# A change to a kernel

A Trainium2 kernel in raw Bass. Each change is traced through the code before it is run; then its result is given, and at the end why.

## The inputs

From the reference program:

~~~python
D_MODEL = 1024
BATCH = 1
SEQ = 128
DEPTH = 2
DEC_BATCH = 1
DEC_SEQ = 512
PAST_LEN = 128
GRID_W = 64
RMS_EPS = 1e-6
LN_EPS = 1e-5
N_MOD = 6
N_BRANCH = 3
RW_HEADS = 8
RW_HEAD_DIM = 64
RW_WIDTH = RW_HEADS * RW_HEAD_DIM
RW_LORA_W = 64
RW_LORA_A = 64
RW_LORA_G = 128
RW_GN_EPS = 64e-5
RW_SIZES = (RW_WIDTH, RW_WIDTH, RW_WIDTH, RW_LORA_W, RW_LORA_W, RW_LORA_A, RW_LORA_A, RW_LORA_G)
RW_COLS = sum(RW_SIZES)
CONV_WIDTH = 512
CONV_KERNEL = 31
ATT_HEADS = 8
ATT_KV_HEADS = 2
ATT_GROUP = ATT_HEADS // ATT_KV_HEADS
HEAD_DIM = 64
ROT_HALF = HEAD_DIM // 2
ROPE_THETA = 10000.0
Q_BLOCK = 128
PEER_HEADS = 8
PEER_N_KEYS = 128
PEER_N_EXPERTS = PEER_N_KEYS * PEER_N_KEYS
PEER_KEY_DIM = 128
PEER_HALF = PEER_KEY_DIM // 2
PEER_TOPK = 16
PEER_CHUNK = 128
IN_SIZES = (RW_COLS, 2 * CONV_WIDTH, ATT_HEADS * HEAD_DIM, ATT_KV_HEADS * HEAD_DIM, ATT_KV_HEADS * HEAD_DIM, N_BRANCH * D_MODEL)
IN_COLS = sum(IN_SIZES)
~~~

The reference program's inputs, by name, type and shape:

~~~text
x_prompt: float32 [1, 128, 1024]
x_sample: float32 [1, 512, 1024]
c: float32 [1, 1024]
cache_k: float32 [1, 2, 128, 2, 64]
cache_v: float32 [1, 2, 128, 2, 64]
state_wkv: float32 [1, 2, 2, 8, 64, 64]
c_ctx: float32 [1024]
w_mod: float32 [2, 1024, 6144]
b_mod: float32 [2, 6144]
w_in: float32 [2, 1024, 6784]
shift_mu_prev: float32 [2, 1920]
shift_mu_next: float32 [2, 1920]
rw_w0: float32 [2, 2, 512]
rw_w2: float32 [2, 2, 64, 512]
rw_a0: float32 [2, 2, 512]
rw_a2: float32 [2, 2, 64, 512]
rw_g2: float32 [2, 128, 512]
rw_k_k: float32 [2, 512]
rw_k_a: float32 [2, 512]
rw_r_k: float32 [2, 512]
rw_gn_w: float32 [2, 512]
rw_gn_b: float32 [2, 512]
w_out_rwkv: float32 [2, 512, 1024]
conv_w: float32 [2, 31, 512]
conv_b: float32 [2, 512]
conv_ln_w: float32 [2, 512]
conv_ln_b: float32 [2, 512]
w_out_conv: float32 [2, 512, 1024]
q_norm: float32 [2, 64]
k_norm: float32 [2, 64]
w_out_attn: float32 [2, 512, 1024]
w_o: float32 [2, 1024, 1024]
peer_wq: float32 [2, 1024, 1024]
peer_keys: float32 [2, 8, 2, 128, 64]
peer_u: float32 [2, 16384, 1024]
peer_v: float32 [2, 16384, 1024]
~~~

## The kernel

This version passes the check below. Parts that the changes do not touch are left out, as marked.

~~~python
from contextlib import ExitStack
import numpy as np
import concourse.bass as bass
from concourse import mybir
F32 = mybir.dt.float32
U32 = mybir.dt.uint32
ALU = mybir.AluOpType
ACT = mybir.ActivationFunctionType
AX = mybir.AxisListType.X
ds = bass.ds
P = 128
D = 1024
KD = D // P
DEPTH = 2
CTX, LAT = 128, 512
NTOK = CTX + LAT
TILES = NTOK // P
NMOD = 6
W = 512
HD = 64
HEADS = 8
PAIRS = HEADS // 2
# ... lines 23 to 30 left out
EXPERTS, KEYS, TOPK = 16384, 128, 16
# ... lines 32 to 40 left out
PROJECTED = ((COL_CONV, 512), (COL_CONV + 512, 512), (0, 512), (512, 512), (1024, 512), (COL_Q, 512), (COL_KV, 256), (COL_LORA, 384))
# ... lines 42 to 45 left out
    def __init__(self, engine, semaphore, base=0):
        self.engine, self.semaphore, self.base, self.n = engine, semaphore, base, 0
# ... lines 48 to 55 left out
class Marks:
    def __init__(self, *names):
        self.names = names
    def after(self, name, turn=0):
        return turn * len(self.names) + self.names.index(name) + 1
    def all(self, turns):
        return turns * len(self.names)
# ... lines 63 to 82 left out
def modulation_load(sp, t, s, layer, chunks, weights, bias, q):
# ... lines 84 to 89 left out
    sp.dma_start(bias[q % n][:, :], t.dram["b_mod"][layer, 0:1, c * 512:(c + 1) * 512]).then_inc(loaded[q % n], 16)
def modulation_product(nc, pe, t, s, chunks, weights, bias, q):
# ... lines 92 to 99 left out
    nc.tensor.matmul(out, t.ones[0:1, 0:2], bias[q % n][0:1, :], start=False, stop=True).then_inc(s["mod_product"], 1)
# ... lines 101 to 111 left out
def modulation_copy(nc, act, t, s, rows, q):
# ... lines 113 to 115 left out
    nc.scalar.copy(rows[q % 2][0:2, :], t.bank[4 + q % 2][0:2, :]).then_inc(s["mod_copied"], 1)
def modulation_store(nc, act, t, s, chunks, q):
    act.wait_ge(s["mod_spread"], q + 1)
    which, half = chunks[q] // 2, chunks[q] % 2
    if modulation_is_gate(chunks[q]):
        for c in range(2):
            nc.scalar.copy(t.gate_rows[:, which // 3, c, half * 512:half * 512 + 512], t.bank[6 + c]).then_inc(s["mod_stored"], 1)
    else:
        columns = t.bank[6][:, 0:8].rearrange("p (j c) -> p j c", c=2)
        target = t.mod[:, chunks[q] * 4:chunks[q] * 4 + 4, :]
        if which in (1, 4):
            nc.scalar.activation(target, columns, ACT.Identity, bias=t.ones[:, 0:1]).then_inc(s["mod_stored"], 1)
        else:
            nc.scalar.copy(target, columns).then_inc(s["mod_stored"], 1)
def modulation_stage(nc, t, s, before, layer):
    chunks = range(4)
    with ExitStack() as mem:
        weights = [mem.enter_context(nc.sbuf_tensor(f"modulation_weights{b}", [P, KD, 512], F32)) for b in range(4)]
        bias = [mem.enter_context(nc.sbuf_tensor(f"modulation_bias{b}", [1, 512], F32)) for b in range(4)]
        rows = [mem.enter_context(nc.sbuf_tensor(f"modulation_rows{b}", [2, 512], F32)) for b in range(2)]
# ... lines 136 to 167 left out
def norm_stage(nc, t, s, before, which, layer):
    with ExitStack() as mem:
        square = mem.enter_context(nc.sbuf_tensor(f"square{which}", [P, D], F32))
        total = mem.enter_context(nc.sbuf_tensor(f"square_sum{which}", [P, TILES], F32))
        root = mem.enter_context(nc.sbuf_tensor(f"rms_root{which}", [P, TILES], F32))
        inverse = mem.enter_context(nc.sbuf_tensor(f"rms_inverse{which}", [P, TILES], F32))
        normed = [mem.enter_context(nc.sbuf_tensor(f"normed{which}_{b}", [P, D], F32)) for b in range(2)]
        turned = t.bank[0:4]
# ... lines 176 to 184 left out
        if not which:
            @block.sync
            def _(sp):
                for c in range(2):
                    at, m = PROJECTED[c]
# ... lines 190 to 196 left out
        def _(act):
            for i in range(TILES):
                if i:
                    act.wait_ge(s["squared"], i)
                nc.scalar.activation(square[:, :], t.x[:, i, :], ACT.Square, accum_out=total[:, i:i + 1]).then_inc(s["squared"], 1)
            act.wait_ge(s["mean"], 1)
            nc.scalar.activation(root[:, :], total[:, :], ACT.Sqrt).then_inc(s["root"], 1)
            for i in range(TILES):
                act.wait_ge(s["turned"], 2 * i + 2)
                for k in range(4):
                    last = nc.scalar.activation(t.h[:, 4 + k, i * P:(i + 1) * P], turned[2 * (i % 2) + 1][:, k * P:(k + 1) * P],
                                                ACT.Identity, bias=t.mod[:, which * KD + 4 + k, min(i, 1):min(i, 1) + 1],
                                                scale=t.mod[:, (which + 1) * KD + 4 + k, min(i, 1):min(i, 1) + 1])
# ... lines 210 to 212 left out
        def _(pe):
            for i in range(TILES):
                pe.wait_ge(s["normed"], i + 1)
                for half in range(2):
# ... lines 217 to 221 left out
                    last.then_inc(s["turned"], 1)
        @block.vector
        def _(dve):
            dve.wait_ge(s["squared"], TILES)
            nc.vector.tensor_scalar(total[:, :], total[:, :], 1.0 / D, RMS_EPS, ALU.mult, ALU.add).then_inc(s["mean"], 1)
            dve.wait_ge(s["root"], 1)
            nc.vector.reciprocal(inverse[:, :], root[:, :]).then_inc(s["inverse"], 1)
            dve.wait_ge(s["inverse"], 1)
            def modulate(i):
                dve.wait_ge(s["turned"], 2 * i + 1)
# ... lines 232 to 236 left out
            for i in range(TILES):
                if i >= 2:
                    dve.wait_ge(s["turned"], 2 * (i - 1))
# ... lines 240 to 246 left out
def project_stage(nc, t, s, before, layer):
    BANKS = 6
    with ExitStack() as mem:
        def sbuf(name, *shape):
            return mem.enter_context(nc.sbuf_tensor("conv_" + name, [P, *shape], F32))
# ... lines 252 to 254 left out
        taps, rows = sbuf("taps", 4, TAPS), sbuf("rows", 3, 4)
        acc = sbuf("acc", 4, CONV_SPAN)
        variance, inverse = sbuf("variance", NTOK), sbuf("inverse", NTOK)
# ... lines 258 to 261 left out
        CONV_A, CONV_GATE, RKV, LORA = 0, 1, 2, 7
        chunks = PROJECTED
        units = [(c, j, g) for c in (CONV_A, CONV_GATE) for j in range(4) for g in range(2)]
# ... lines 265 to 330 left out
        def _(pe):
            def means():
                pe.wait_ge(s["convolved"], 4 * TAPS)
                for g in range(2):
                    at, m = span(g)
# ... lines 336 to 363 left out
        def _(act):
            for n in range(VECTORS, len(units)):
# ... lines 366 to 372 left out
                if n == first_lora + 5:
                    act.wait_ge(s["scaled"], 4)
# ... lines 375 to 379 left out
                if units[n][0] == CONV_GATE:
                    nc.scalar.activation(target(n), t.bank[n % BANKS][:, 0:width(n)], ACT.Sigmoid).then_inc(s["scalar_emptied"], 1)
                else:
                    nc.scalar.copy(target(n), t.bank[n % BANKS][:, 0:width(n)]).then_inc(s["scalar_emptied"], 1)
            act.wait_ge(s["scalar_emptied"], len(units) - VECTORS)
        @block.vector
        def _(dve):
            for at in (0, CTX + 1, LORA_W - 1):
                nc.vector.memset(t.lora[:, :, at:at + 1], 0.0).then_inc(s["padded"], 1)
            for at in (0, HALF_TAPS + CTX, CONV_W - HALF_TAPS):
                nc.vector.memset(t.conv_in[:, :, at:at + HALF_TAPS], 0.0).then_inc(s["padded"], 1)
# ... lines 391 to 397 left out
            for j in range(4):
                for g, (lo, m) in enumerate(GROUPS):
# ... lines 400 to 408 left out
            for g, (lo, m) in enumerate(GROUPS):
                dve.wait_ge(s["mean"], g + 1)
                at, _ = span(g)
                nc.vector.scalar_tensor_tensor(out=centred[:, :, lo:lo + m], in0=stat_bank[g][:, 0:m].unsqueeze(1).to_broadcast([P, 4, m]),
                                               scalar=-1.0 / W, in1=acc[:, :, at:at + m], op0=ALU.mult, op1=ALU.add).then_inc(s["centred"], 1)
            for g, (lo, m) in enumerate(GROUPS):
                dve.wait_ge(s["variance"], g + 1)
                nc.vector.tensor_scalar(variance[:, lo:lo + m], stat_bank[g][:, 0:m], 1.0 / W, LN_EPS, ALU.mult, ALU.add
# ... lines 417 to 419 left out
            done.step(nc.vector.reciprocal(inverse[:, :], variance[:, :]))
            done.step(nc.vector.tensor_tensor(centred[:, :, :], centred[:, :, :], inverse[:, :].unsqueeze(1).to_broadcast([P, 4, NTOK]), ALU.mult))
            for j in range(4):
                nc.vector.tensor_scalar(centred[:, j, :], centred[:, j, :], rows[:, 1, j:j + 1], rows[:, 2, j:j + 1], ALU.mult, ALU.add
                                        ).then_inc(s["scaled"], 1)
            dve.wait_ge(s["scaled"], 4)
            dve.wait_ge(s["sigmoid"], 1)
            done.step(nc.vector.tensor_tensor(t.y_conv[:, :, :], centred[:, :, :], square[:, :, :], ALU.mult))
PROJECT = ("loaded0", "loaded1", "product", "scalar_emptied", "vector_emptied", "zeroed", "zero_stored",
           "stored0", "stored1", "stored2", "stored3", "gated", "padded", "taps_loaded", "convolved", "mean", "squared", "variance",
           "centred", "with_eps", "root", "scaled", "sigmoid", "vector_steps")
def qk_stage(nc, t, s, before, layer):
    with ExitStack() as mem:
        def sbuf(name, *shape):
            return mem.enter_context(nc.sbuf_tensor("qk_" + name, [P, *shape], F32))
        square = t.inputs_ahead[:, 0:TILES * 640].rearrange("p (t n) -> p t n", t=TILES)
        total, root, inverse = (sbuf(n, TILES * 10) for n in ("total", "root", "inverse"))
        gain, rope = sbuf("gain", 640), sbuf("rope", 4, 2, HD)
        rotated = sbuf("rotated", 640)
        keys = sbuf("keys", TILES + 1, 2, P)
        block = mem.enter_context(nc.Block())
        gate_rows, gate_banks, gate_bank = t.y_rw, t.bank[6:8], t.bank[5]
# ... lines 442 to 444 left out
        def _(sp):
# ... lines 446 to 451 left out
            sp.dma_start(keys[:, TILES, 0, :], t.dram["cache_k"][layer, :, :]).then_inc(s["cache_loaded"], 16)
# ... lines 453 to 465 left out
        def _(act):
            nc.scalar.activation(square[:, :, :], t.qkv[:, :, 0:640], ACT.Square).then_inc(s["squared"], 1)
            act.wait_ge(s["vector_steps"], 2)
            nc.scalar.activation(root[:, :], total[:, :], ACT.Sqrt).then_inc(s["root"], 1)
            for b in range(2):
                act.wait_ge(s["gate_product"], b + 1)
                nc.scalar.copy(gate_rows[:, b, CTX:NTOK], gate_banks[b][:, :]).then_inc(s["gate_emptied"], 1)
            for i in range(TILES + 1):
                act.wait_ge(s["turned"], i + 1)
                nc.scalar.copy(t.keys[:, :, i * P:(i + 1) * P],
                               t.bank[i % 2][:, 0:2 * P].rearrange("p (v n) -> p v n", v=2)).then_inc(s["copied"], 1)
                if i < TILES:
                    act.wait_ge(s["q_turned"], i + 1)
                    nc.scalar.copy(t.q_turned[:, :, i * P:(i + 1) * P], t.bank[2 + i % 2].rearrange("p (j n) -> p j n", j=PAIRS)).then_inc(s["q_copied"], 1)
                if i == 0:
                    act.wait_ge(s["gate_product"], 3)
                    nc.scalar.copy(gate_rows[:, 0:2, 0:CTX], gate_bank[:, 0:2 * P].rearrange("p (b n) -> p b n", b=2)).then_inc(s["gate_emptied"], 1)
            act.wait_ge(s["copied"], TILES + 1)
# ... lines 484 to 486 left out
        def _(pe):
# ... lines 488 to 493 left out
            for b in range(2):
                lo, m = GROUPS[0]
                for k in range(KD):
                    last = nc.tensor.matmul(gate_bank[:, b * P:(b + 1) * P], t.gate_weights[:, b, k, :], t.h[:, k, lo:lo + m], start=(k == 0), stop=(k == KD - 1))
            last.then_inc(s["gate_product"], 1)
            for i in range(TILES + 1):
                pe.wait_ge(s["keys_ready"], 3 * (i + 1) if i < TILES else 3 * TILES + 2)
                if i >= 2:
                    pe.wait_ge(s["copied"], i - 1)
                for v in range(2):
                    last = nc.tensor.transpose(t.bank[i % 2][:, v * P:(v + 1) * P], keys[:, i, v, :], t.ident[:, :])
                last.then_inc(s["turned"], 1)
                if i < TILES:
                    if i >= 2:
                        pe.wait_ge(s["q_copied"], i - 1)
                    for j in range(PAIRS):
                        last = nc.tensor.transpose(t.bank[2 + i % 2][:, j * P:(j + 1) * P], t.qkv[:, i, j * P:(j + 1) * P], t.ident[:, :])
                    last.then_inc(s["q_turned"], 1)
        @block.vector
        def _(dve):
            done = Steps(dve, s["vector_steps"])
            groups = total[:, :].rearrange("p (t g) -> p t g", t=TILES)
            dve.wait_ge(s["squared"], 1)
            done.step(nc.vector.tensor_reduce(groups, square[:, :, :].rearrange("p t (g e) -> p t g e", e=HD), AX, ALU.add))
            done.step(nc.vector.tensor_scalar(total[:, :], total[:, :], 1.0 / HD, RMS_EPS, ALU.mult, ALU.add))
            dve.wait_ge(s["root"], 1)
            done.step(nc.vector.reciprocal(inverse[:, :], root[:, :]))
            all_heads = t.qkv[:, :, 0:640].rearrange("p t (g e) -> p t g e", e=HD)
            done.step(nc.vector.tensor_tensor(all_heads, all_heads, inverse[:, :].rearrange("p (t g) -> p t g", t=TILES).unsqueeze(3)
                                              .to_broadcast([P, TILES, 10, HD]), ALU.mult))
            dve.wait_ge(s["loaded"], 48)
            done.step(nc.vector.tensor_tensor(t.qkv[:, :, 0:640], t.qkv[:, :, 0:640],
                                              gain[:, :].unsqueeze(1).to_broadcast([P, TILES, 640]), ALU.mult))
            dve.wait_ge(s["cache_loaded"], 16)
            for i in range(TILES + 1):
                if 0 < i < TILES:
                    x = t.qkv[:, i, 0:640]
                    halves = x.rearrange("p (g h c e) -> p g h c e", g=10, h=2, c=2)
                    out = rotated[:, :].rearrange("p (g h c e) -> p g h c e", g=10, h=2, c=2)
                    sin = rope[:, i - 1, 1, :].rearrange("p (h c e) -> p h c e", h=2, c=2)
                    for c in range(2):
                        done.step(nc.vector.tensor_tensor(out[:, :, :, c, :], halves[:, :, :, 1 - c, :],
                                                          sin[:, :, c, :].unsqueeze(1).to_broadcast([P, 10, 2, 16]), ALU.mult))
                    done.step(nc.vector.tensor_tensor(heads(x), heads(x), rope[:, i - 1, 0, :].unsqueeze(1).to_broadcast([P, 10, HD]), ALU.mult))
                    done.step(nc.vector.tensor_tensor(x, x, rotated[:, :], ALU.add))
                if i < TILES:
                    nc.vector.tensor_copy(keys[:, i, 0, :], t.qkv[:, i, 512:640]).then_inc(s["keys_ready"], 1)
                    own = t.qkv[:, i, 512:640]
                else:
                    own = keys[:, i, 0, :]
                for v in range(2):
                    nc.vector.tensor_copy(keys[:, i, 1, v * HD:(v + 1) * HD], own[:, (1 - v) * HD:(2 - v) * HD]).then_inc(s["keys_ready"], 1)
            dve.wait_ge(s["keys_ready"], 3 * TILES + 2)
QK = ("gate_first", "gate_loaded", "gate_product", "gate_emptied", "gate_stored", "q_turned", "q_copied", "loaded", "cache_loaded", "stored", "squared", "root", "turned", "copied", "keys_ready", "vector_steps")
# ... lines 548 to 582 stand in the diff
            first = 2 * (i + 1)
            if h < 6:
                b = first + h // 3
                return [(gate_bank[:, 0:LAT], b % GATE_PLACES, k, GROUPS[1]) for k in range(KD)[h % 3 * 3:h % 3 * 3 + 3]]
            return [(gate_bank[:, (h - 6) * P:(h - 5) * P], (first + h - 6) % GATE_PLACES, k, GROUPS[0]) for k in range(KD)]
        @block.sync
        def _(sp):
            sp.dma_start(mu_lora[:, :, :], t.dram["mu_lora"][layer, :, :, :]).then_inc(s["mu_loaded"], 16)
            sp.dma_start(t.mu[:, :, :], t.dram["mu_rows"][layer, :, :].partition_broadcast(P)).then_inc(s["mu_rows_loaded"], 16)
            sp.dma_start(t.gate_weights[:, 0:2, :, :].rearrange("p b k n -> p b (k n)"),
                         t.dram["w_gate"][layer, GATE_PLACES:GATE_PLACES + 2, :, :, :].rearrange("b p k n -> p b (k n)")).then_inc(s["gate_loaded"], 16)
            for i in range(TILES):
                sp.wait_ge(s["gate_emptied"], 3 * (i + 1))
                pair, slot = i + 1, (i + 1) % 2
                sp.dma_start(t.dram["gate_scratch"][2 * pair:2 * pair + 2, :, :].rearrange("b p n -> p b n"), gate_rows[:, slot * 2:slot * 2 + 2, :]
                             ).then_inc(gate_stored[slot], 16)
            sp.wait_ge(s["mu_rows_loaded"], 16)
            sp.wait_ge(gate_stored[0], 32)
            sp.wait_ge(gate_stored[1], 48)
        @block.gpsimd
        def _(pool):
# ... lines 604 to 635 stand in the diff
                    pe.wait_ge(s["gate_emptied"], 3 * i + h // 3)
                for out, place, k, (lo, m) in gate_part(i, h):
# ... lines 638 to 668 stand in the diff
                out = t.lora_mixed[:, j, lo:lo + m]
                shifted.step(nc.vector.tensor_scalar(out, t.lora[:, j, at:at + m], mu_lora_own[:, j:j + 1], None, ALU.mult))
# ... lines 671 to 699 stand in the diff
        def _(act):
            def empty_gates(i, n):
                act.wait_ge(s["gate_product"], 3 * i + n + 1)
                if n == 0 and i >= 2:
                    act.wait_ge(gate_stored[(i + 1) % 2], 16 * (i // 2))
                slot = (i + 1) % 2 * 2
                if n < 2:
                    nc.scalar.copy(gate_rows[:, slot + n, CTX:NTOK], gate_bank[:, 0:LAT]).then_inc(s["gate_emptied"], 1)
# ... lines 708 to 730 stand in the diff
RW_BLOCKS = 12
def rwkv_inputs_stage(nc, t, s, before, layer):
    VECTOR = Marks("own", "from_prev", "from_next", "shift_sum", "z", "kk", "rk", "rk_row", "kk_sum", "kk_eps", "a0", "a1", "w0", "w1",
                   "rk_sum", "bonus", "kk_inverse", "kk_done", *[f"{n}{d}" for d in range(2) for n in ("removal", "factor", "key")])
    SCALAR = Marks("kk_square", "kk_root", "a0", "a1", "gate", "decay_sigmoid0", "decay_sigmoid1", "decay0", "decay1")
    W0, A0, K_K, K_A, R_K = 0, 2, 4, 5, 6
    with ExitStack() as mem:
        def sbuf(name, *shape):
            return mem.enter_context(nc.sbuf_tensor("rw_in_" + name, [P, *shape], F32))
        rows, mu = sbuf("rows", 7, W), t.mu
        mu_own = sbuf("mu_own", 3 * W)
        w2, a2, g2 = sbuf("w2", W), sbuf("a2", W), sbuf("g2", W)
        lora = t.lora_mixed
        cur, prev, following = sbuf("cur", 3 * W), sbuf("prev", 3 * W), sbuf("next", 3 * W)
        z = sbuf("z", 4, W)
        extra = sbuf("extra", 2, W)
        per = [sbuf(f"direction{d}", 3, W) for d in range(2)]
        square, rk, a = sbuf("square", W), sbuf("rk", W), sbuf("a", 2, W)
        total, root, inverse, dot = (sbuf(n, HEADS) for n in ("total", "root", "inverse", "dot"))
        lora_tile = sbuf("lora_tile", 3, P)
        gate_weights = [sbuf(f"gate_weights{b}", KD, P) for b in range(2)]
        gate_rows = t.y_rw
        GATES_HERE = GATE_BLOCKS - GATES_BESIDE_ATTENTION
        block = mem.enter_context(nc.Block())
        gate_loaded = (s["gate_loaded0"], s["gate_loaded1"])
        gate_stored = (s["gate_stored0"], s["gate_stored1"], s["gate_stored2"], s["gate_stored3"])
        stores = (s["z_stored"], s["extra_stored"], s["per0_stored"], s["per1_stored"])
        @block.sync
        def _(sp):
            def load(i):
                for k, buffer in enumerate((prev, cur, following)):
                    sp.dma_start(buffer[:, :], t.dram["rkv_scratch"][ds(i * CORE_ROWS + k, P), :]).then_inc(s["tile_loaded"], 16)
            def store(i):
                at = ds(i * P, P)
                sp.wait_ge(s["vector"], VECTOR.after("kk_done", i))
                sp.sem_inc(s["loads_allowed"], 1)
                sp.dma_start(t.dram["rw_scratch"][at, 0:4, :], z[:, :, :]).then_inc(stores[0], 16)
                for d in range(2):
                    sp.wait_ge(s["vector"], VECTOR.after(f"key{d}", i))
                    sp.sem_inc(s["loads_allowed"], 1)
                    sp.wait_ge(s["scalar"], SCALAR.after(f"decay{d}", i))
                    sp.sem_inc(s["loads_allowed"], 1)
                    sp.dma_start(t.dram["rw_scratch"][at, 6 + 3 * d:9 + 3 * d, :], per[d][:, :, :]).then_inc(stores[2 + d], 16)
                sp.wait_ge(s["scalar"], SCALAR.after("gate", i))
                sp.sem_inc(s["loads_allowed"], 1)
                sp.dma_start(t.dram["rw_scratch"][at, 4:6, :], extra[:, :, :]).then_inc(stores[1], 16)
# ... lines 777 to 780 left out
            with sp.Fori(1, TILES) as i:
                sp.wait_ge(s["vector"], VECTOR.after("z", i - 1))
# ... lines 783 to 807 left out
        def _(pe):
# ... lines 809 to 816 left out
            def products(i):
                pe.wait_ge(s["lora_taken"], i + 1)
                if i:
                    pe.wait_ge(s["vector"], VECTOR.after("w1", i - 1))
                    pe.wait_ge(s["scalar"], SCALAR.after("gate", i - 1))
# ... lines 822 to 839 left out
        def _(act):
# ... lines 841 to 843 left out
            def empty(b):
# ... lines 845 to 847 left out
                nc.scalar.copy(gate_rows[:, b % 4, CTX:NTOK], t.bank[5 + b % 2][:, 0:LAT])
                nc.scalar.copy(gate_rows[:, b % 4, 0:CTX], t.bank[7][:, 0:CTX]).then_inc(s["gate_emptied"], 1)
            nc.scalar.copy(lora_tile[:, :, :], lora[:, :, 0:P]).then_inc(s["lora_taken"], 1)
            for i in range(TILES):
                empty(2 * i)
                act.wait_ge(s["vector"], VECTOR.after("kk", i))
                nc.scalar.activation(square[:, :], z[:, 3, :], ACT.Square).then_inc(s["scalar"], 1)
                act.wait_ge(s["vector"], VECTOR.after("kk_eps", i))
                nc.scalar.activation(root[:, :], total[:, :], ACT.Sqrt).then_inc(s["scalar"], 1)
                if i + 1 < TILES:
                    act.wait_ge(s["products"], i + 1)
                    nc.scalar.copy(lora_tile[:, :, :], lora[:, :, (i + 1) * P:(i + 2) * P]).then_inc(s["lora_taken"], 1)
                for d in range(2):
                    act.wait_ge(s["vector"], VECTOR.after(f"a{d}", i))
# ... lines 862 to 865 left out
                nc.scalar.copy(extra[:, 1, :], t.bank[4][:, :]).then_inc(s["scalar"], 1)
                empty(2 * i + 1)
                for d in range(2):
                    act.wait_ge(s["vector"], VECTOR.after(f"w{d}", i))
                    nc.scalar.activation(per[d][:, 0, :], per[d][:, 0, :], ACT.Sigmoid).then_inc(s["scalar"], 1)
                for d in range(2):
                    act.wait_ge(s["scalar"], SCALAR.after(f"decay_sigmoid{d}", i))
# ... lines 873 to 876 left out
        def _(dve):
# ... lines 878 to 882 left out
            def spread(ap):
                return ap.unsqueeze(2).to_broadcast([P, HEADS, HD])
            def tile(i, repeated):
                done = Steps(dve, s["vector"], i * len(VECTOR.names))
# ... lines 887 to 902 left out
                dve.wait_ge(s["scalar"], SCALAR.after("kk_square", i))
                done.step(v.tensor_reduce(total[:, :], heads(square[:, :]), AX, ALU.add))
                done.step(v.tensor_scalar(total[:, :], total[:, :], KK_EPS, None, ALU.add))
# ... lines 906 to 916 left out
                dve.wait_ge(s["scalar"], SCALAR.after("kk_root", i))
                done.step(v.reciprocal(inverse[:, :], root[:, :]))
                done.step(v.tensor_tensor(heads(kk), heads(kk), spread(inverse[:, :]), ALU.mult))
                for d in range(2):
                    dve.wait_ge(s["scalar"], SCALAR.after(f"a{d}", i))
# ... lines 922 to 929 left out
def wkv_stage(nc, t, s, before, layer):
    QUADS = 2
# ... lines 932 to 934 left out
    HB = P // 2
    BLOCKS = (slice(0, HB), slice(HB, P))
    FIRST, SECOND = (BLOCKS[0], BLOCKS[1]), (BLOCKS[1], BLOCKS[0])
    with ExitStack() as mem:
        def sbuf(name, *shape):
            return mem.enter_context(nc.sbuf_tensor("wkv_" + name, [P, *shape], F32))
# ... lines 941 to 948 left out
        turned = [both(f"turned{q}", 2, 4, P) for q in range(QUADS)]
        scale = [both(f"scale{b}", PAIRS, 2) for b in range(2)]
        state, first_state, start = both("state", PAIRS, HD), both("first_state", PAIRS, HD), both("start", PAIRS, P)
        inverse = [both(f"inverse{b}", 2, 4, HB) for b in range(2)]
# ... lines 953 to 1022 left out
        def _(pe):
# ... lines 1024 to 1037 left out
            def turn(n, half, d):
                i, p = n // 2, n % 2 * 2 + half
                if half:
                    if n:
                        wait("rhs_copied", d, n)
                else:
                    wait("factored", d, i + 1)
                    wait("scale_done", d, i + 1)
                    if n > 1:
                        wait("state_done", d, n - 1)
                    elif n:
                        wait("inv_ready", d, 1)
                for j in range(4):
                    source = query[d][:, j, :] if j < 2 else key[i % 2][d][:, j - 2, :]
                    last = nc.tensor.transpose(pass_bank(d, 1 - half)[:, j * P:(j + 1) * P], source[:, p * P:(p + 1) * P], t.ident[:, :])
                last.then_inc(signal("turned", d), 1)
# ... lines 1054 to 1197 left out
        def _(act):
            def wait(name, d, n):
                act.wait_ge(signal(name, d), n)
            def exponentials(i, d):
                wait("summed", d, i + 1)
                nc.scalar.activation(query[d][:, 1, :], pass_bank(d, 0), ACT.Exp)
                nc.scalar.activation(key[i % 2][d][:, 0, :], pass_bank(d, 0), ACT.Exp, scale=-1.0).then_inc(signal("sum_read", d), 1)
                wait("before_done", d, i + 1)
                nc.scalar.activation(query[d][:, 0, :], query[d][:, 0, :], ACT.Exp).then_inc(signal("exps_done", d), 1)
# ... lines 1207 to 1210 left out
            def copy_turned(n, half, d):
                wait("turned", d, 2 * n + half + 1)
                nc.scalar.copy(turned[n % 2][d][:, half, :, :], pass_bank(d, 1 - half).rearrange("p (j n) -> p j n", j=4)).then_inc(signal("turn_copied", d), 1)
            def copy_right_side(n, d):
                wait("rhs", d, n + 1)
                nc.scalar.copy(rhs[d][:, :, :], heads(pass_bank(d, 0)[:, 0:4 * HD])).then_inc(signal("rhs_copied", d), 1)
            def copy_first(n, d):
                wait("u_first", d, n + 1)
                nc.scalar.copy(u[d][FIRST[d], :, :], heads(pass_bank(d, 0)[FIRST[d], 0:4 * HD])).then_inc(signal("u_first_copied", d), 1)
            def copy_second(n, d):
                wait("u", d, n + 1)
                nc.scalar.copy(u[d][SECOND[d], :, :], heads(pass_bank(d, 0)[SECOND[d], 0:4 * HD])).then_inc(signal("u_copied", d), 1)
            def copy_out(n, d):
# ... lines 1224 to 1226 left out
                nc.scalar.copy(out[n % 2][d][:, :], pass_bank(d, 1)[:, 0:4 * HD]).then_inc(signal("out_copied", d), 1)
# ... lines 1228 to 1254 left out
        def _(dve):
# ... lines 1256 to 1264 left out
            def factors(i, d):
                wait("exps_done", d, i + 1)
                keys = key[i % 2][d]
# ... lines 1268 to 1270 left out
                v.tensor_tensor(keys[:, 0, :], keys[:, 0, :], own[d][:, 1, :], ALU.mult).then_inc(signal("factored", d), 1)
# ... lines 1272 to 1277 left out
            def begin_inverse(n):
                for d in range(2):
                    wait("masked", d, 4 * n + 4)
                    for rows in BLOCKS:
                        v.tensor_tensor(inverse[n % 2][d][rows, 1, :, :], gram[d][n % 2][rows, :, 0, rows],
                                        block_masks[d][rows, 0, :].unsqueeze(1).to_broadcast([HB, 4, HB]), ALU.mult).then_inc(signal("paired", d), 1)
                for d in range(2):
                    wait("side", d, n + 1)
                    v.tensor_tensor(inverse[n % 2][d][:, 0, :, :], blocks(pass_bank(d, 1)[:, 0:4 * HB]),
                                    block_masks[1 - d][:, 0, :].unsqueeze(1).to_broadcast([P, 4, HB]), ALU.mult).then_inc(signal("paired", d), 1)
# ... lines 1288 to 1386 left out
def rwkv_output_stage(nc, t, s, before, layer):
    VECTOR = Marks("sum", "head_sum", "mean", "centred", "head_square", "eps", "inverse", "normed", "weighted", "biased", "bonus", "y")
    SCALAR = Marks("square", "root")
    chunks = range(4, 2 * NMOD)
    with ExitStack() as mem:
        def sbuf(name, *shape):
            return mem.enter_context(nc.sbuf_tensor("rw_out_" + name, [P, *shape], F32))
        def both(name, *shape):
            return [sbuf(f"{name}{b}", *shape) for b in range(2)]
        rows = sbuf("rows", 2, W)
        outs, extra, y = both("outs", 2, W), both("extra", 2, W), both("y", W)
        o, square = sbuf("o", W), sbuf("square", W)
        total, root, inverse = (sbuf(n, HEADS) for n in ("total", "root", "inverse"))
        gates, out_weights, product = both("gates", 2, NTOK), both("out_weights", 2, 4, P), sbuf("product", LAT)
# ... lines 1401 to 1410 left out
        def _(sp):
            def load_branch(n):
# ... lines 1413 to 1417 left out
                sp.dma_start(gates[n % 2][:, :, :], t.dram["gate_scratch"][3 * n + 1:3 * n + 3, :, :].rearrange("r p n -> p r n")).then_inc(gates_loaded[n % 2], 16)
            def load_tile(i):
                if i >= 2:
                    sp.wait_ge(s["vector"], VECTOR.after("y", i - 2))
                at = slice(i * P, (i + 1) * P)
# ... lines 1423 to 1435 left out
        def _(pe):
# ... lines 1437 to 1451 left out
            def turn(i):
                pe.wait_ge(s["vector"], VECTOR.after("y", i))
                if i:
                    pe.wait_ge(s["y_copied"], i)
                for j in range(4):
                    last = nc.tensor.transpose(turn_bank[:, j * P:(j + 1) * P], y[i % 2][:, j * P:(j + 1) * P], t.ident[:, :])
                last.then_inc(s["turned"], 1)
# ... lines 1459 to 1483 left out
        def _(dve):
# ... lines 1485 to 1488 left out
            def turn(i):
                dve.wait_ge(s["turned"], i + 1)
                v.tensor_copy(t.y_rw[:, :, i * P:(i + 1) * P], turn_bank.rearrange("p (j n) -> p j n", j=4)).then_inc(s["y_copied"], 1)
# ... lines 1492 to 1532 left out
def merge_stage(nc, t, s, before, layer):
    BANKS = 8
    FIRST = 2
    with ExitStack() as mem:
        def sbuf(name, *shape):
            return mem.enter_context(nc.sbuf_tensor("merge_" + name, [P, *shape], F32))
        gates, out_weights = sbuf("gates", KD, NTOK), sbuf("out_weights", KD, 4, P)
# ... lines 1540 to 1543 left out
        units = [(i, g) for i in range(KD) for g in range(2)]
# ... lines 1545 to 1612 left out
        self.scores, self.table_start = t.scores, t.table_start
# ... lines 1614 to 1619 left out
        self.index = [sbuf(f"index{b}", TOPK, dtype=U32) for b in range(4)]
# ... lines 1621 to 1651 left out
def peer_query_stage(nc, t, s, before):
    with ExitStack() as mem:
        queries = mem.enter_context(nc.sbuf_tensor("query_context", [P, HEADS, CTX], F32))
        scores = mem.enter_context(nc.sbuf_tensor("query_scores", [P, HEADS, 2, KEYS], F32))
        keys = t.key_rows.rearrange("p (h n) -> p h n", h=HEADS)
# ... lines 1657 to 1727 left out
def peer_stage(nc, t, s, before, layer):
# ... lines 1729 to 1731 left out
    with ExitStack() as mem:
        def sbuf(name, *shape, dtype=F32):
            return mem.enter_context(nc.sbuf_tensor("peer_" + name, [P, *shape], dtype))
# ... lines 1735 to 1737 left out
        scores, find = t.scores, t.find
        query, keys = sbuf("query", LAT), t.key_rows.rearrange("p (h n) -> p h n", h=HEADS)
        score_rows = t.score_rows.rearrange("p (i c n) -> p i c n", i=TILES - 1, c=2)
        turned_banks, query_bank, score_banks = (t.bank[5], t.bank[4]), t.bank[4], t.bank[6:8]
        total, inverse = both("total", 1), both("inverse", 1)
        top, least, index = find.top, find.least, find.index
        power, share = both("power", TOPK), both("share", TOPK)
        dots, active, weight = both("dots", TOPK), both("active", TOPK), both("weight", TOPK)
        rows = [sbuf(f"rows{k}", 2 * D) for k in range(RING)]
# ... lines 1747 to 1780 left out
            pe.sem_inc(s["mixed"], RING)
# ... lines 1782 to 1949 left out
def layer_stages(nc, t, stages, layer):
    modulation_stage(nc, t, stages["modulation"], stages["peer"], layer)
    with ExitStack() as held:
        def sbuf(stack, name, *shape):
            return stack.enter_context(nc.sbuf_tensor(name, [P, *shape], F32))
        t.y_rw, t.y_conv, t.y_attn = (sbuf(held, n, 4, NTOK) for n in ("y_rw", "y_conv", "y_attn"))
# ... lines 1956 to 1978 left out
    with ExitStack() as held:
# ... lines 1980 to 1982 left out
        t.scores = [held.enter_context(nc.sbuf_tensor(f"peer_scores{b}", [P, 2, KEYS], F32)) for b in range(2)]
        t.find = LookUp(t, lambda name, *shape, dtype=F32: held.enter_context(nc.sbuf_tensor("look_up_" + name, [P, *shape], dtype)))
# ... lines 1985 to 1987 left out
def build(nc, d):
    with ExitStack() as stack:
        t = Tensors(d)
        def sbuf(name, shape, dtype=F32):
            return stack.enter_context(nc.sbuf_tensor(name, shape, dtype))
        stages = stage_semaphores(nc, stack)
        t.psum = stack.enter_context(nc.psum_tensor("psum", [P, 8, 512], F32))
        t.bank = [t.psum[:, b, :] for b in range(8)]
        t.ident = sbuf("ident_sb", [P, P])
# ... lines 1997 to 2030 left out
        before = (row < col) if direction == 0 else (row > col)
# ... lines 2032 to 2046 left out
def rope_rows():
    inverse = (10000.0 ** (-np.arange(0, 32, 2, dtype=np.float32) / 32)).astype(np.float32)
    token = np.arange(LAT)
    out = np.zeros((LAT, 2, HD), np.float32)
    for h, place in enumerate((token // 64, token % 64)):
        angle = place[:, None].astype(np.float32) * inverse
        for c in range(2):
            at = h * 32 + c * 16
# ... lines 2055 to 2107 left out
~~~

## The check

Each version is built for the chip and then run in the instruction-level simulator with its race detector on. The run must end, and the outputs must be finite and agree with the reference within bounds. A version can fail by a data race, a semaphore race, a deadlock, NaN or inf, wrong values, a read of memory that it has not written, or a refusal by the build. The simulator fills memory that was never written with NaN and refuses most reads of bytes that still belong to an earlier tile.

## Change 1, to the kernel above

~~~diff
--- before.py
+++ after.py
@@ -548,35 +548,34 @@
 def attention_stage(nc, t, s, before, layer):
     scale = HD ** -0.5
     NK = 5 * P
-    UNITS = TILES * HEADS
-    units = [divmod(u, HEADS) for u in range(UNITS)]
-    tensor_order, vector_order, scalar_order = ["scores0", "scores1"], ["max0", "bias0", "max1", "bias1"], ["exp0"]
-    for u, (i, h) in enumerate(units):
-        ahead = u + 2 < UNITS
-        tensor_order += [f"turned{u}"] + [f"y_turned{i - 1}"] * (h == 0 and i > 0) + [f"mixed{u}"] + [f"scores{u + 2}"] * ahead
-        vector_order += [f"copied{u}"] + [f"y_copied{i - 1}"] * (h == 0 and i > 0)
-        vector_order += [f"inverse{i}", f"y{i}"] * (h == HEADS - 1) + [f"max{u + 2}", f"bias{u + 2}"] * ahead
-        scalar_order += [f"exp{u + 1}"] * (u + 1 < UNITS) + [f"copied{u}"] * (i > 0)
-    TENSOR = Marks(*tensor_order, f"y_turned{TILES - 1}")
+    ROUNDS = TILES * PAIRS
+    rounds = [divmod(r, PAIRS) for r in range(ROUNDS)]
+    bounds = [f"{what}{{0}}_{e}" for e in range(2) for what in ("max", "bias")] + [f"{what}{{0}}_{e}" for e in range(2) for what in ("inverse", "scaled")]
+    tensor_order, vector_order, scalar_order = ["scores0"], [name.format(0) for name in bounds], ["exp0_0", "exp0_1"]
+    for r, (i, p) in enumerate(rounds):
+        ahead = r + 1 < ROUNDS
+        tensor_order += [f"turned{r}_0", f"turned{r}_1"] + [f"scores{r + 1}"] * ahead + [f"mixed{r}"]
+        vector_order += [f"copied{r}_0"] + [f"y_copied{i - 1}"] * (p == 0 and i > 0) + [f"copied{r}_1"]
+        vector_order += [name.format(r + 1) for name in bounds] * ahead
+        scalar_order += [f"copied{r}_0", f"copied{r}_1"] * (i > 0) + [f"exp{r + 1}_0", f"exp{r + 1}_1"] * ahead
+    TENSOR = Marks(*tensor_order)
     VECTOR = Marks(*vector_order, f"y_copied{TILES - 1}")
     SCALAR = Marks(*scalar_order)
     GATE_HEADS = (2, 5, 7)
     with ExitStack() as mem:
         def sbuf(name, *shape):
             return mem.enter_context(nc.sbuf_tensor("attention_" + name, [P, *shape], F32))
-        largest, bias, inverse = (sbuf(n, HEADS) for n in ("largest", "bias", "inverse"))
-        total = [sbuf(f"total{b}", HEADS) for b in range(2)]
-        probs = [sbuf(f"probs{b}", NK) for b in range(2)]
-        probs_turned = [sbuf(f"probs_turned{b}", NK) for b in range(2)]
-        y = sbuf("y", W)
+        largest, bias, total, inverse = (sbuf(n, HEADS) for n in ("largest", "bias", "total", "inverse"))
+        probs = [sbuf(f"probs{e}", NK) for e in range(2)]
+        probs_turned = [sbuf(f"probs_turned{e}", NK) for e in range(2)]
         mu_lora, mu_lora_own = sbuf("mu_lora", 2, 3), sbuf("mu_lora_own", 3)
         gate_rows = t.y_rw
         block = mem.enter_context(nc.Block())
         gate_stored = (s["gate_stored0"], s["gate_stored1"])
-        LORA_UNITS = [(HEADS + 1 + 3 * n, j, g) for n, (j, g) in enumerate((j, g) for j in range(3) for g in range(2))]
-        scores_of = [t.psum[:, 2 * b:2 * b + 2, :].rearrange("p a n -> p (a n)") for b in range(2)]
-        y_bank, turned_bank, gate_bank, mixed_bank = t.bank[4], t.bank[5], t.bank[6], t.bank[7]
-        turned_last = y_bank
+        LORA_ROUNDS = [(PAIRS + 1 + 2 * n, j, g) for n, (j, g) in enumerate((j, g) for j in range(3) for g in range(2))]
+        scores_of = [t.psum[:, 2 * e:2 * e + 2, :].rearrange("p a n -> p (a n)") for e in range(2)]
+        turned_banks, gate_bank, mixed_bank = t.bank[4:6], t.bank[6], t.bank[7]
+        turned_last = [scores_of[e][:, NK + P:NK + 2 * P] for e in range(2)]
         def blocks_of(i):
             return 5 if i else 1
         def gate_part(i, h):
@@ -604,32 +603,27 @@
             clear(pool, before)
         @block.tensor
         def _(pe):
-            def scores(u):
-                i, h = units[u]
-                b = HD * (h % 2)
-                v = 0 if h // 4 == h % 2 else 1
-                out, lhs = scores_of[u % 2], t.q_turned[b:b + HD, h // 2, i * P:(i + 1) * P]
-                if i:
-                    nc.tensor.matmul(out[:, 0:512], lhs, t.keys[b:b + HD, v, P:5 * P], start=True, stop=True)
-                    last = nc.tensor.matmul(out[:, 512:640], lhs, t.keys[b:b + HD, v, 5 * P:6 * P], start=True, stop=True)
-                else:
-                    last = nc.tensor.matmul(out[:, 0:P], lhs, t.keys[b:b + HD, v, 0:P], start=True, stop=True)
+            def scores(r):
+                i, p = rounds[r]
+                if r:
+                    pe.wait_ge(s["scalar"], SCALAR.after(f"exp{r - 1}_1"))
+                for lo, hi in ((0, 512), (512, NK)) if i else ((0, P),):
+                    for e in range(2):
+                        rows, v = slice(e * HD, e * HD + HD), 0 if p // 2 == e else 1
+                        at = P if i else 0
+                        last = nc.tensor.matmul(scores_of[e][:, lo:hi], t.q_turned[rows, p, i * P:(i + 1) * P], t.keys[rows, v, at + lo:at + hi],
+                                                start=True, stop=True)
                 last.then_inc(s["tensor"], 1)
-            def turn_y(i):
-                pe.wait_ge(s["vector"], VECTOR.after(f"y{i}"))
-                for j in range(PAIRS):
-                    last = nc.tensor.transpose(y_bank[:, j * P:(j + 1) * P], y[:, j * P:(j + 1) * P], t.ident[:, :])
+            def turn(r, e):
+                i, _ = rounds[r]
+                pe.wait_ge(s["vector"], VECTOR.after(f"scaled{r}_{e}"))
+                for j in range(blocks_of(i)):
+                    out = turned_last[e] if j == 4 else turned_banks[e][:, j * P:(j + 1) * P]
+                    last = nc.tensor.transpose(out, probs[e][:, j * P:(j + 1) * P], t.ident[:, :])
                 last.then_inc(s["tensor"], 1)
-            scores(0)
-            scores(1)
-            for u, (i, h) in enumerate(units):
-                pe.wait_ge(s["scalar"], SCALAR.after(f"exp{u}"))
-                if i and h == 1:
-                    pe.wait_ge(s["vector"], VECTOR.after(f"y_copied{i - 1}"))
-                for j in range(blocks_of(i)):
-                    out = turned_last[:, 0:P] if j == 4 else turned_bank[:, j * P:(j + 1) * P]
-                    last = nc.tensor.transpose(out, probs[u % 2][:, j * P:(j + 1) * P], t.ident[:, :])
-                last.then_inc(s["tensor"], 1)
+            def gates(r, e):
+                i, p = rounds[r]
+                h = 2 * p + e
                 if i == TILES - 1 and h == 0:
                     pe.wait_ge(s["gate_loaded"], 16)
                 if h in (0, 3, 6):
@@ -638,31 +632,58 @@
                     last = nc.tensor.matmul(out, t.gate_weights[:, place, k, :], t.h[:, k, lo:lo + m], start=(k == 0), stop=(k == KD - 1))
                 if h in GATE_HEADS:
                     last.then_inc(s["gate_product"], 1)
+            def mix(r):
+                i, p = rounds[r]
+                at = p // 2 * HD
+                pe.wait_ge(s["vector"], VECTOR.after(f"copied{r}_1"))
                 if i:
-                    pe.wait_ge(s["scalar"], SCALAR.after(f"copied{u}"))
-                    if h == 0:
-                        turn_y(i - 1)
-                pe.wait_ge(s["vector"], VECTOR.after(f"copied{u}"))
-                at = (h // 4) * HD
+                    pe.wait_ge(s["scalar"], SCALAR.after(f"copied{r}_1"))
+                    if p == 0:
+                        pe.wait_ge(s["vector"], VECTOR.after(f"y_copied{i - 1}"))
                 for j in range(blocks_of(i)):
                     v = t.cached_v[:, at:at + HD] if j == 4 else t.qkv[:, j + (i > 0), 640 + at:640 + at + HD]
-                    last = nc.tensor.matmul(mixed_bank[:, h * HD:(h + 1) * HD], probs_turned[u % 2][:, j * P:(j + 1) * P], v,
-                                            start=(j == 0), stop=(j == blocks_of(i) - 1))
+                    for e in range(2):
+                        last = nc.tensor.matmul(mixed_bank[e * HD:e * HD + HD, p * P:(p + 1) * P], v, probs_turned[e][:, j * P:(j + 1) * P],
+                                                start=(j == 0), stop=(j == blocks_of(i) - 1))
                 last.then_inc(s["tensor"], 1)
-                if u + 2 < UNITS:
-                    scores(u + 2)
-            turn_y(TILES - 1)
+            scores(0)
+            for r in range(ROUNDS):
+                turn(r, 0)
+                gates(r, 0)
+                turn(r, 1)
+                if r + 1 < ROUNDS:
+                    scores(r + 1)
+                gates(r, 1)
+                mix(r)
         @block.vector
         def _(dve):
-            def bound(u):
-                i, h = units[u]
-                dve.wait_ge(s["tensor"], TENSOR.after(f"scores{u}"))
-                nc.vector.tensor_reduce(largest[:, h:h + 1], scores_of[u % 2][:, 0:blocks_of(i) * P], AX, ALU.max).then_inc(s["vector"], 1)
-                dve.wait_ge(s["vector"], VECTOR.after(f"max{u}"))
+            def bound(r, e):
+                i, p = rounds[r]
+                h = 2 * p + e
+                if e == 0:
+                    dve.wait_ge(s["tensor"], TENSOR.after(f"scores{r}"))
+                nc.vector.tensor_reduce(largest[:, h:h + 1], scores_of[e][:, 0:blocks_of(i) * P], AX, ALU.max).then_inc(s["vector"], 1)
+                dve.wait_ge(s["vector"], VECTOR.after(f"max{r}_{e}"))
                 nc.vector.tensor_scalar(bias[:, h:h + 1], largest[:, h:h + 1], -scale, None, ALU.mult).then_inc(s["vector"], 1)
+            def divide(r, e):
+                i, p = rounds[r]
+                h, n = 2 * p + e, blocks_of(i) * P
+                dve.wait_ge(s["scalar"], SCALAR.after(f"exp{r}_{e}"))
+                nc.vector.reciprocal(inverse[:, h:h + 1], total[:, h:h + 1]).then_inc(s["vector"], 1)
+                dve.wait_ge(s["vector"], VECTOR.after(f"inverse{r}_{e}"))
+                nc.vector.tensor_scalar(probs[e][:, 0:n], probs[e][:, 0:n], inverse[:, h:h + 1], None, ALU.mult).then_inc(s["vector"], 1)
+            def prepare(r):
+                for e in range(2):
+                    bound(r, e)
+                for e in range(2):
+                    divide(r, e)
+            def copy_turned(r, e):
+                n = 4 * P if rounds[r][0] else P
+                dve.wait_ge(s["tensor"], TENSOR.after(f"turned{r}_{e}"))
+                nc.vector.tensor_copy(probs_turned[e][:, 0:n], turned_banks[e][:, 0:n]).then_inc(s["vector"], 1)
             def copy_y(i):
-                dve.wait_ge(s["tensor"], TENSOR.after(f"y_turned{i}"))
-                nc.vector.tensor_copy(t.y_attn[:, :, i * P:(i + 1) * P], y_bank[:, :].rearrange("p (j n) -> p j n", j=PAIRS)).then_inc(s["vector"], 1)
+                dve.wait_ge(s["tensor"], TENSOR.after(f"mixed{(i + 1) * PAIRS - 1}"))
+                nc.vector.tensor_copy(t.y_attn[:, :, i * P:(i + 1) * P], mixed_bank[:, :].rearrange("p (j n) -> p j n", j=PAIRS)).then_inc(s["vector"], 1)
             shifted = Steps(dve, s["lora_shifted"])
             def shift_lora(j, g):
                 (lo, m), at = GROUPS[g], LORA_PAD[g]
@@ -671,29 +692,20 @@
                 for k, begin in enumerate((at - 1, at + 1)):
                     shifted.step(nc.vector.scalar_tensor_tensor(out=out, in0=t.lora[:, j, begin:begin + m], scalar=mu_lora[:, k, j:j + 1], in1=out,
                                                                 op0=ALU.mult, op1=ALU.add))
-            bound(0)
-            bound(1)
+            prepare(0)
             dve.wait_ge(s["mu_loaded"], 16)
             shifted.step(nc.vector.tensor_tensor(mu_lora_own[:, :], mu_lora[:, 0, :], mu_lora[:, 1, :], ALU.add))
             shifted.step(nc.vector.tensor_scalar(mu_lora_own[:, :], mu_lora_own[:, :], -1.0, 1.0, ALU.mult, ALU.add))
-            for u, (i, h) in enumerate(units):
-                for at, j, g in LORA_UNITS:
-                    if u == at:
+            for r, (i, p) in enumerate(rounds):
+                copy_turned(r, 0)
+                if i and p == 0:
+                    copy_y(i - 1)
+                copy_turned(r, 1)
+                if r + 1 < ROUNDS:
+                    prepare(r + 1)
+                for at, j, g in LORA_ROUNDS:
+                    if r == at:
                         shift_lora(j, g)
-                n = 4 * P if i else P
-                dve.wait_ge(s["tensor"], TENSOR.after(f"turned{u}"))
-                nc.vector.tensor_copy(probs_turned[u % 2][:, 0:n], turned_bank[:, 0:n]).then_inc(s["vector"], 1)
-                if i and h == 0:
-                    copy_y(i - 1)
-                if h == HEADS - 1:
-                    dve.wait_ge(s["scalar"], SCALAR.after(f"exp{u}"))
-                    nc.vector.reciprocal(inverse[:, :], total[i % 2][:, :]).then_inc(s["vector"], 1)
-                    dve.wait_ge(s["vector"], VECTOR.after(f"inverse{i}"))
-                    dve.wait_ge(s["tensor"], TENSOR.after(f"mixed{u}"))
-                    nc.vector.tensor_tensor(y[:, :].rearrange("p (h e) -> p h e", e=HD), mixed_bank[:, :].rearrange("p (h e) -> p h e", e=HD),
-                                            inverse[:, :].unsqueeze(2).to_broadcast([P, HEADS, HD]), ALU.mult).then_inc(s["vector"], 1)
-                if u + 2 < UNITS:
-                    bound(u + 2)
             copy_y(TILES - 1)
             dve.wait_ge(s["vector"], VECTOR.all(1))
         @block.scalar
@@ -708,23 +720,24 @@
                 else:
                     nc.scalar.copy(gate_rows[:, slot:slot + 2, 0:CTX], gate_bank[:, 0:2 * P].rearrange("p (b n) -> p b n", b=2)
                                    ).then_inc(s["gate_emptied"], 1)
-            def exponentials(u):
-                i, h = units[u]
-                act.wait_ge(s["vector"], VECTOR.after(f"bias{u}"))
-                n = blocks_of(i) * P
-                nc.scalar.activation(probs[u % 2][:, 0:n], scores_of[u % 2][:, 0:n], ACT.Exp, bias=bias[:, h:h + 1],
-                                     scale=scale, accum_out=total[i % 2][:, h:h + 1]).then_inc(s["scalar"], 1)
-            exponentials(0)
-            for u, (i, h) in enumerate(units):
-                if u:
-                    act.wait_ge(s["tensor"], TENSOR.after(f"turned{u - 1}"))
-                if u + 1 < UNITS:
-                    exponentials(u + 1)
-                if i:
-                    act.wait_ge(s["tensor"], TENSOR.after(f"turned{u}"))
-                    nc.scalar.copy(probs_turned[u % 2][:, 4 * P:NK], turned_last[:, 0:P]).then_inc(s["scalar"], 1)
-                if h in GATE_HEADS:
-                    empty_gates(i, GATE_HEADS.index(h))
+            def exponentials(r, e):
+                i, p = rounds[r]
+                h, n = 2 * p + e, blocks_of(i) * P
+                act.wait_ge(s["vector"], VECTOR.after(f"bias{r}_{e}"))
+                nc.scalar.activation(probs[e][:, 0:n], scores_of[e][:, 0:n], ACT.Exp, bias=bias[:, h:h + 1],
+                                     scale=scale, accum_out=total[:, h:h + 1]).then_inc(s["scalar"], 1)
+            for e in range(2):
+                exponentials(0, e)
+            for r, (i, p) in enumerate(rounds):
+                for e in range(2):
+                    if i:
+                        act.wait_ge(s["tensor"], TENSOR.after(f"turned{r}_{e}"))
+                        nc.scalar.copy(probs_turned[e][:, 4 * P:NK], turned_last[e]).then_inc(s["scalar"], 1)
+                    if e == 1 and r + 1 < ROUNDS:
+                        for ahead in range(2):
+                            exponentials(r + 1, ahead)
+                    if 2 * p + e in GATE_HEADS:
+                        empty_gates(i, GATE_HEADS.index(2 * p + e))
             act.wait_ge(s["gate_emptied"], 3 * TILES)
 ATTENTION = ("mu_loaded", "mu_rows_loaded", "lora_shifted", "tensor", "vector", "scalar", "gate_loaded", "gate_product", "gate_emptied", "gate_stored0", "gate_stored1")
 RW_R, RW_K, RW_V, RW_KK, RW_BONUS, RW_GATE, RW_DIRECTION = 0, 1, 2, 3, 4, 5, 6
~~~

### Trace

**1. The hunks.**
- Hunk 1: `UNITS` (40 heads) become `ROUNDS` = 20 head pairs. The marks of `s["tensor"]`, `s["vector"]`, `s["scalar"]` are rebuilt. `total` is single, `y` goes, `probs[e]` and `probs_turned[e]` are per head of the pair. `scores_of[0]` is banks 0–1, `scores_of[1]` banks 2–3, `turned_banks` banks 4–5, gate bank 6, mixed bank 7. `turned_last[e]` is columns 768:896 of `scores_of[e]`.
- Hunk 2: `scores(r)` does both heads; `turn(r, e)` and `gates(r, e)` are new.
- Hunk 3: `mix(r)` swaps operands and writes `mixed_bank[e*HD:e*HD+HD, p*P:(p+1)*P]`; new PE loop; DVE gains `divide`, `prepare`, `copy_turned`; `copy_y` reads `mixed_bank`.
- Hunk 4: new DVE loop with `LORA_ROUNDS`; the old division goes.
- Hunk 5: ACT loop runs two copies, two exponentials and the gate empties per round.

**2. Do the marks match the increments?**
PE emits `scores0`, then per round `turned r_0`, `turned r_1`, `scores r+1`, `mixed r`; `gates` increments only `gate_product`. DVE's `prepare` emits max0, bias0, max1, bias1, inverse0, scaled0, inverse1, scaled1, the order of `bounds`. ACT emits `copied r_0`, `copied r_1` (when `i`), then `exp r+1_0`, `exp r+1_1`. All three lists agree, and each semaphore has one incrementing engine.

**3. Where does `turned_last` lie?**
`NK + P` = 768, so columns 768:896 of a 1024-column view: bank 1 columns 256:384 for e = 0, bank 3 columns 256:384 for e = 1. Score columns 512:640 lie in the same banks at columns 0:128. The bytes are disjoint and the banks are shared. The Trainium skill, page "PSUM — Partial Sum Buffer", states that two engines on one bank × quadrant collide even at disjoint columns, a TensorE write against a ScalarE read included.

**4. Waits removed with the old loop.**
The old order put `scores(u + 2)` after `pe.wait_ge(s["scalar"], SCALAR.after(f"copied{u}"))`, and `turned_last` was bank 4, apart from the score banks. ACT's wait on `turned{u - 1}` also goes. The new PE order is `turn(r, 0)`, `gates(r, 0)`, `turn(r, 1)`, `scores(r + 1)`, `gates(r, 1)`, `mix(r)`; the wait on ACT's copy now sits in `mix`, after `scores(r + 1)`.

**5. Is `scores(r + 1)` ordered after ACT's read of `turned_last`?**
Rounds 0–3 have i = 0, one block, no `j == 4` and no ACT copy; `scores(4)` writes banks 0–3 after `exp3_1`.
Round 4 (i = 1, p = 0): the scalar marks are `exp0_0`=1 … `exp4_1`=10, `copied4_0`=11, `copied4_1`=12. The tensor marks are `turned4_0`=18, `turned4_1`=19, `scores5`=20.
- `turn(4, 1)` writes bank 3 columns 256:384 at `j == 4` and raises tensor to 19.
- ACT waits for tensor ≥ 19 and runs `nc.scalar.copy(probs_turned[e][:, 4 * P:NK], turned_last[e])`, reading bank 3, all 128 partitions.
- PE enters `scores(5)`, whose only wait is `SCALAR.after("exp4_1")` = 10, met before `turn(4, 1)` could start. It issues matmuls to bank 0, bank 2, then `(512, NK)` to bank 1 and bank 3.

The waits in `turn` are on `scaled4_e`, which follow only the exponentials 9 and 10. PE never sees scalar ≥ 11 until `mix(4)`. The wait on `gate_emptied` in `gates(4, 0)` (h = 0, value 3) covers ACT work of round 3 only. So the PE write to bank 3 and the ACT read of bank 3 both start from the same event, tensor = 19, with no edge between them. The same holds for bank 1 and `copied4_0`. The pattern repeats in rounds 4 to 18; round 19 has no `scores(20)`. This is an unordered TensorE-write against ScalarE-read pair on one PSUM bank.

**6. Does `turn(r, 0)` write bank 1 while it is still read?**
`scaled r_0` follows `exp r_0` and, in DVE order, both `max` reads. ACT's `exp r_1` reads banks 2–3 only, and `turn(r, 1)` waits for `scaled r_1`. The earlier copy `copied r-1_e` is awaited in `mix(r - 1)`. Both transposes are covered.

**7. SBUF and bank reuse.**
- `probs[e]` rewritten by `exp r+1_e`: it waits `bias r+1_e`, which follows DVE's wait on `scores r+1`. The Trainium skill, page "TensorE: Matmul & The Clock Gate", states that matmuls start and end in program order, so both turns of round r are done. The removed `turned{u - 1}` wait is replaced by this chain.
- `turned_banks[e]` rewritten by `turn(r + 1, e)`: `mix(r)` waited for the DVE's `copied r_1`, a count that includes `copied r_0`.
- `probs_turned[e]` rewritten in round r+1: both copies wait for `turned r+1_e`, a tensor count above `mixed r`.
- `total[:, h]`: rewritten four rounds later, after `bias`, which follows DVE's own wait on the earlier `inverse`. `bias[:, h]` is rewritten after `divide` waited on that `exp`.
- `mixed_bank`: `copy_y(0)` waits `mixed3`; `mix(4)` waits `y_copied0`.
None of these leaves a gap.

**8. `mix`: operands and accumulation.**
`v` is [128 keys, 64] stationary, `probs_turned` [128 keys, 128 queries] moving, output 64 partitions starting at 0 or 64. The two open groups use quadrants 0–1 and 2–3 of bank 7, so each `start` clears only its own bits. A later pair clears bits but leaves finished data. Pair p = 1 holds heads 2, 3 with `at` = 0, as `h // 4` gave; p = 2 gives 64. Partition `e*64 + d`, block p is channel 128p + 64e + d, the layout that the old transpose gave `y_attn`. In `scores`, `p // 2 == e` equals `h // 4 == h % 2`, and keys `P:5P`, `5P:6P` are unchanged. The two row tiles write different banks. Values hold.

**9. Is there a cycle through the gate waits?**
Round 1 (h = 2, 3): `gates(1, 0)` raises `gate_product` to 1; ACT at e = 0 empties it before `exp2`; `gates(1, 1)` waits `gate_emptied` ≥ 1, met. Round 2, h = 5: ACT runs `exp3` (needs `scores3`, issued before `gates(2, 1)`), then empties; `gates(3, 0)` waits ≥ 2, and DVE's `scaled3_0` needs only `exp3_0`. Round 3, h = 7: `gates(4, 0)` waits ≥ 3, given after `exp4`, which needs `bias4` after `copied3_1`. Round 4: `copy_y(0)` needs `mixed3`, already issued. Every wait is reachable.

**10. `LORA_ROUNDS`.**
The rounds are 5, 7, 9, 11, 13, 15, all below 20, so six shifts run. SBUF use shrinks.

**11. Weighing.**
Marks, values and progress hold. The one fault is step 5: from round 4 on, `scores(r + 1)` writes banks 1 and 3 while ACT's copy of `turned_last[e]` from those banks is unordered with it. The missing edge exists on every schedule, and for bank 3 both sides are released by the same increment. The bytes are disjoint, so a detector that compared bytes alone would stay silent; with bank conflicts counted, the version is expected to fail with a data race on PSUM in round 4 of the first layer.

Verdict before the run: it fails with a data race (chance of passing: 22 in 100).

### Result

The version failed with a data race.

~~~text
PsumBankConflict: PSUM bank conflict (core 0): PE WRITE(psum) and the earlier Activation READ(psum) both use PSUM bank 1, partitions 0-31, and nothing orders them: the earlier instruction is Activation instruction #108 and engine PE is only synchronized with Activation instructions through #107.
Prior Instruction I-2920 : ACT TensorCopy wait:S[bank0_3]>=18 out=[dt.float32@attention_probs_turned0_set+512:[[640, 128], [1, 128]]] in=[dt.float32@psum_set+768:[[4096, 128], [1, 128]]]  update:S[bank0_5]++1
Current Instruction I-1872 :  PE Matmult out=[dt.float32@psum_set+512:[[4096, 128], [1, 128]]] in=[dt.float32@keys_set+640:[[1536, 64], [1, 128]], dt.float32@q_turned_set+768:[[2560, 64], [1, 128]]] start_tensor_calc=True stop_tensor_calc=True tile_size=(64, 128) tile_position=(0, 0) 
~~~

## Trying a fix

Step 5 found this. I-2920 waits for tensor 18, `turned4_0`, and copies `psum_set+768`, bank 1; I-1872 is the `(512, NK)` matmul of `scores(5)` into `psum_set+512`. PE must see `copied{r - 1}_1`; waiting inside `scores` covers banks 1 and 3 in every later round.

~~~diff
--- before.py
+++ after.py
@@ -607,5 +607,5 @@
                 i, p = rounds[r]
                 if r:
-                    pe.wait_ge(s["scalar"], SCALAR.after(f"exp{r - 1}_1"))
+                    pe.wait_ge(s["scalar"], SCALAR.after(f"copied{r - 1}_1" if rounds[r - 1][0] else f"exp{r - 1}_1"))
                 for lo, hi in ((0, 512), (512, NK)) if i else ((0, P),):
                     for e in range(2):
~~~

Both copies of the previous round now finish before its successor's scores touch banks 1 and 3, and the larger count also includes `exp{r - 1}_1`. No cycle appears: ACT needs only `turned` marks, earlier scores and gate products that PE issued before this wait. Rounds with i = 0 keep their old wait. No mark is added. What remains is a second fault hidden behind the first, perhaps in a left-out stage, which the recounted reuse makes unlikely. Chance of passing: 88 in 100.

The patched version passed the check.

The run confirms that the patched version passes the check; it was not run on a chip. The patch cures the fault. Its wait also holds back the matmuls into banks 0 and 2, which need only the old wait. "ACT needs only `turned` marks, earlier scores and gate products" is false: ACT also waits for DVE's `bias` marks and for `gate_stored`. Those up to `copied{r - 1}_1` rest on work that does not need `scores(r)`, so no cycle follows.

## Why change 1 failed

The rule that decides the case comes from the Trainium skill, page "PSUM — Partial Sum Buffer": two engines on one bank × quadrant collide even at disjoint columns. In the earlier kernel `turned_last` was bank 4, outside the score banks, and `scores(u + 2)` came after PE's wait for `copied{u}`. On a chip, an overlap raises `PSUM_COLLISION` and the read mostly returns wrong data; whether the timing overlaps there was not run.

The trace in hindsight. Step 5 decided it, resting on the bank placement in step 3. It led with bank 3, but the detector met bank 1 first, the pair it named second. The doubt in step 11 is settled: the detector counts bank conflicts at disjoint bytes. The same wait in the patched version closes the bank 3 pair. Step 11 named one fault and left out a further pair from the same missing wait: DVE's `max` read of banks 1 and 3 for round r + 1 waits only for `scores{r + 1}` and was also unordered with ACT's copies; the new wait orders it too. The words of steps 5 and 11 that both sides for bank 3 start from, or are released by, the increment to tensor 19 are false for PE: `scores(5)` waits for no tensor mark and follows `turn(4, 1)` in program order. The missing edge is the same.

To carry over. When a change places a second result in the spare columns of a PSUM bank that TensorE also writes, check that every two accesses to the bank by different engines, reads against reads included, are ordered, whether or not the columns overlap, unless they keep to different quadrants.
